# A change to a kernel

A Trainium2 kernel in Tile for eight cores. Each change is traced through the code before it is run; then its result is given, and at the end why.

## The inputs

From the reference program:

~~~python
D_MODEL = 1024
BATCH = 1
SEQ = 256
DEPTH = 1
SSM_WIDTH = D_MODEL // 2
SSM_GROUP = 16
SSM_GROUPS = SSM_WIDTH // SSM_GROUP
SSM_STATE = 64
DT_MIN = 1e-3
DT_MAX = 1e-1
ATTN_HEADS = 8
HEAD_DIM = 64
ATTN_WIDTH = ATTN_HEADS * HEAD_DIM
MOBA_BLOCK = 256
MOBA_TOPK = 3
Q_CHUNK = 16
D_FF = 4 * D_MODEL
RMS_EPS = 1e-6
NEG_INF = -1e30
IN_COLS = SSM_WIDTH + 3 * ATTN_WIDTH + 2 * D_MODEL
kernel_name = "hybrid_s5_moba_gated_block"
_drawn_inputs = setup_float32
def setup_float32(seed: int = 0) -> dict:
    key = jax.random.key(0)
    ks = jax.random.split(key, 24)
    f32 = jnp.float32
    def nrm(k, shape, scale):
        return jax.random.normal(k, shape, f32) * scale
    def gain(k):
        return 1.0 + 0.01 * jax.random.normal(k, (DEPTH, D_MODEL), f32)
    x = jax.random.normal(ks[0], (BATCH, SEQ, D_MODEL), f32)
    lam_re = -0.5 + 0.01 * jax.random.normal(ks[1], (DEPTH, SSM_GROUPS, SSM_STATE), f32)
    lam_im = (math.pi * jnp.arange(SSM_STATE, dtype=f32))[None, None, :] \
        + 0.01 * jax.random.normal(ks[2], (DEPTH, SSM_GROUPS, SSM_STATE), f32)
    log_dt = jax.random.uniform(ks[3], (DEPTH, SSM_GROUPS), f32,
                                minval=math.log(DT_MIN), maxval=math.log(DT_MAX))
    return {
        "x": x,
        "g_pre_mix": gain(ks[4]),
        "w_in": nrm(ks[5], (DEPTH, D_MODEL, IN_COLS), D_MODEL ** -0.5),
        "lam_re": lam_re,
        "lam_im": lam_im,
        "log_dt": log_dt,
        "b_re": nrm(ks[6], (DEPTH, SSM_GROUPS, SSM_STATE, SSM_GROUP), (2 * SSM_GROUP) ** -0.5),
        "b_im": nrm(ks[7], (DEPTH, SSM_GROUPS, SSM_STATE, SSM_GROUP), (2 * SSM_GROUP) ** -0.5),
        "c_re": nrm(ks[8], (DEPTH, SSM_GROUPS, SSM_GROUP, SSM_STATE), (2 * SSM_STATE) ** -0.5),
        "c_im": nrm(ks[9], (DEPTH, SSM_GROUPS, SSM_GROUP, SSM_STATE), (2 * SSM_STATE) ** -0.5),
        "d_skip": nrm(ks[10], (DEPTH, SSM_WIDTH), 1.0),
        "w_glu": nrm(ks[11], (DEPTH, SSM_WIDTH, SSM_WIDTH), SSM_WIDTH ** -0.5),
        "b_glu": nrm(ks[12], (DEPTH, SSM_WIDTH), 0.01),
        "w_branch_a": nrm(ks[13], (DEPTH, SSM_WIDTH, D_MODEL), SSM_WIDTH ** -0.5),
        "w_branch_b": nrm(ks[14], (DEPTH, ATTN_WIDTH, D_MODEL), ATTN_WIDTH ** -0.5),
        "w_out": nrm(ks[15], (DEPTH, D_MODEL, D_MODEL), D_MODEL ** -0.5),
        "g_post_mix": gain(ks[16]),
        "g_pre_ffn": gain(ks[17]),
        "w_ff1": nrm(ks[18], (DEPTH, D_MODEL, D_FF), D_MODEL ** -0.5),
        "w_ff2": nrm(ks[19], (DEPTH, D_FF, D_MODEL), D_FF ** -0.5),
        "g_post_ffn": gain(ks[20]),
    }
def setup_float32(seed=0):
    import zlib
    import numpy as np
    out = dict(_drawn_inputs(seed))
    spreads = {}
    factors = {'g_pre_mix': 5.971,
     'lam_re': 200.0,
     'b_glu': 62.422,
     'g_post_mix': 200.0,
     'g_pre_ffn': 200.0,
     'g_post_ffn': 200.0,
     'lam_im': 35.56,
     'log_dt': 40.056,
     'b_re': 50.28,
     'b_im': 50.416,
     'c_re': 50.008,
     'c_im': 49.168}
    for name, (base, spread) in spreads.items():
        noise = np.random.default_rng([zlib.crc32(name.encode()), seed]).standard_normal(out[name].shape)
        drawn = base * np.exp(spread * noise) if base else spread * noise
        out[name] = __import__('jax').numpy.asarray(drawn.astype(out[name].dtype))
    for name, factor in factors.items():
        out[name] = (out[name] * factor).astype(out[name].dtype)
    return out
def setup_inputs():
    return {k: jnp.asarray(v).astype(jnp.bfloat16) for k, v in setup_float32(0).items()}
~~~

## The kernel

This version passes the check below. Parts that the changes do not touch are left out, as marked.

~~~python
import math
import concourse.bass as bass
from concourse import mybir
ALL = ("core_a", "core_b", "hbm")
BF = mybir.dt.bfloat16
F32 = mybir.dt.float32
F32R = mybir.dt.float32r
I32 = mybir.dt.int32
OP = mybir.AluOpType
ACTF = mybir.ActivationFunctionType
GROUP = [list(range(8))]
NEG = -1e30
EPS = 1e-6
MAGIC = 12582912.0
TWO_PI = 6.2831849
def input_shard_spec():
    cols = (None, None, ALL)
    return {
        "lam_re": (None, ALL, None),
        "lam_im": (None, ALL, None),
        "log_dt": (None, ALL),
        "b_re": (None, ALL, None, None),
# ... lines 23 to 33 left out
def kernel(tc, ins, outs):
    nc = tc.nc
    V, A, G, T, SP = nc.vector, nc.scalar, nc.gpsimd, nc.tensor, nc.sync
# ... lines 37 to 42 left out
    ):
        def bank(shape, dtype=F32, name="bank"):
            return psp.tile(shape, dtype, name=name, tag="bank")
        def t(shape, dtype=F32, name="t"):
            return sb.tile(shape, dtype, name=name, tag=name)
        def bc(ap, axis, shape):
            return ap.unsqueeze(axis).to_broadcast(shape)
        xn = t([128, 2, 1024], BF, "xn")
# ... lines 51 to 55 left out
        bre = t([128, 2, 16], BF, "bre")
        bim = t([128, 2, 16], BF, "bim")
# ... lines 58 to 63 left out
        A.dma_start(out=li[:], in_=ins["lam_im"][0].rearrange("(i g) p -> (g p) i", g=2))
        A.dma_start(out=lr[:], in_=ins["lam_re"][0].rearrange("(i g) p -> (g p) i", g=2))
        G.dma_start(out=ldt4[:], in_=ins["log_dt"][0:1].to_broadcast([128, 4]))
        G.dma_start(out=gpre_b[:], in_=ins["g_pre_mix"][0].rearrange("(p f) -> p f", f=8))
# ... lines 68 to 70 left out
        wsv = t([128, 8, 2, 64], BF, "wsv")
# ... lines 72 to 74 left out
        dsk_b = t([64, 1], BF, "dsk_b")
# ... lines 76 to 86 left out
        wba = t([128, 4, 128], BF, "wba")
        SP.dma_start(out=wba[:], in_=ins["w_branch_a"][0].rearrange("(p f) n -> p f n", f=4))
        wo = t([128, 1024], BF, "wo")
# ... lines 90 to 112 left out
        warm = t([128, 512], BF, "warm")
        V.memset(warm[:], 0.0)
        warm_ps = pwp.tile([128, 512], F32, name="warm_ps")
        def warmup(n, cols=512):
            for _ in range(n):
                T.matmul(warm_ps[:, 0:cols], warm[:, 0:128], warm[:, 0:cols], start=True, stop=True)
        warmup(6)
        ident = t([128, 128], BF, "ident")
        V.memset(ident[:], 1.0)
        G.affine_select(ident[:], ident[:], [[-1, 128]], OP.is_equal, 0.0, base=0, channel_multiplier=1)
        mneg = t([128, 2], F32, "mneg")
# ... lines 124 to 126 left out
        hpi = t([128, 1], F32, "hpi")
        V.memset(hpi[:], math.pi / 2)
        pcol = t([128, 1], I32, "pcol")
        mv_i = t([128, 72], I32, "mv_i")
        krow = t([128, 256], I32, "krow")
# ... lines 132 to 135 left out
        mag = t([128, 5, 2], F32, "mag")
# ... lines 137 to 141 left out
        pw = t([128, 2, 576], BF, "pw")
# ... lines 143 to 145 left out
        ident_f = t([128, 128], F32, "ident_f")
        V.tensor_copy(ident_f[:], ident[:])
        qtok = t([128, 4], I32, "qtok")
        qtok_f = t([128, 4], F32, "qtok_f")
# ... lines 150 to 152 left out
        mv = t([128, 72], F32, "mv")
# ... lines 154 to 161 left out
        for g in range(2):
            V.tensor_copy(ldt[64 * g : 64 * g + 64, :], ldt4[64 * g : 64 * g + 64, g::2])
        def band(dst_name, src, width, msk):
            o_i = t([128, width], I32, dst_name + "_i")
            V.tensor_scalar(o_i[:], src, msk, None, op0=OP.bitwise_and)
            o_f = t([128, width], F32, dst_name)
            V.tensor_copy(o_f[:], o_i[:])
            return o_f
# ... lines 170 to 174 left out
        ctb = t([128, 2, 192], BF, "ctb")
        V.memset(ctb[:], 0.0)
        mask = t([128, 2, 256], BF, "mask")
# ... lines 178 to 195 left out
        thd = t([128, 2], F32, "thd")
        V.scalar_tensor_tensor(thd[:], li[:], 1 / (2 * math.pi), dt[:], OP.mult, OP.mult)
        lrd = t([128, 2], F32, "lrd")
        lid = t([128, 2], F32, "lid")
        V.tensor_mul(lrd[:], lr[:], rden[:])
        V.tensor_mul(lid[:], li[:], rden[:])
        ss = t([128, 2], F32, "ss")
        junk = t([128, 1024], BF, "junk")
        junk2 = t([128, 1024], BF, "junk2")
        A.activation(junk[:], xn[:, 0, :], ACTF.Square, accum_out=ss[:, 0:1])
        A.activation(junk2[:], xn[:, 1, :], ACTF.Square, accum_out=ss[:, 1:2])
        G.tensor_tensor(mag[:, 1, :], ecst[:], ld[:], OP.pow)
        S3 = [128, 2, 16]
        bl = t([128, 2, 2, 16], F32, "bl")
        tm = t([128, 2, 2, 16], F32, "tm")
        V.tensor_mul(bl[:, 0], bre[:], bc(lrd[:], 2, S3))
        V.tensor_mul(tm[:, 0], bim[:], bc(lid[:], 2, S3))
        arg = t([128, 2, 64], F32, "arg")
        V.tensor_mul(arg[:], bc(mv[:, 8:72], 1, [128, 2, 64]), bc(thd[:], 2, [128, 2, 64]))
        V.tensor_add(bl[:, 0], bl[:, 0], tm[:, 0])
        ms = t([128, 2], F32, "ms")
        V.tensor_scalar(ms[:], ss[:], 1.0 / 1024, EPS, op0=OP.mult, op1=OP.add)
        rstd = t([128, 2], F32, "rstd")
        G.tensor_tensor(rstd[:], ms[:], mneg[:], OP.pow)
        G.tensor_mul(bl[:, 1], bim[:], bc(lrd[:], 2, S3))
        G.tensor_mul(tm[:, 1], bre[:], bc(lid[:], 2, S3))
        G.tensor_sub(bl[:, 1], bl[:, 1], tm[:, 1])
        xpa = bank([128, 4, 256], BF, "xpa")
        xpb = bank([128, 4, 256], BF, "xpb")
        xpc = bank([128, 2, 256], BF, "xpc")
        xp = [xpa[:, k] for k in range(4)] + [xpb[:, k] for k in range(2)] + [xpc[:, k] for k in range(2)]
        for a in range(2):
            for k in (6, 7, 0, 1, 2, 3, 4, 5):
                T.transpose(xp[k][:, 128 * a : 128 * a + 128], xn[:, a, k::8], ident[:])
            if a == 0:
                warmup(1)
        trs = t([128, 2, 2, 8], F32, "trs")
        A.activation(trs[:, 0], args[:], ACTF.Sin, scale=TWO_PI)
        A.activation(trs[:, 1], aabs[:], ACTF.Sin, bias=hpi[:, 0:1], scale=-TWO_PI)
        xg = t([128, 8, 256], F32R, "xg")
        xh = t([128, 8, 256], BF, "xh")
        def x_out(dst, k, eng):
            if eng is A:
                A.activation(dst[:, k, :], xp[k], ACTF.Copy, scale=gpre[:, k : k + 1])
            else:
                V.tensor_scalar(dst[:, k, :], xp[k], gpre[:, k : k + 1], None, op0=OP.mult)
        for k in range(6):
            x_out(xh, k, A)
        rn2 = t([128, 2, 64], F32, "rn2")
        x_out(xh, 6, V)
        x_out(xh, 7, V)
        V.tensor_mul(mag[:, 2, :], mag[:, 1, :], mag[:, 1, :])
        V.tensor_scalar(rn2[:], arg[:], MAGIC, MAGIC, op0=OP.add, op1=OP.subtract)
        V.tensor_mul(mag[:, 3:5, :], mag[:, 1:3, :], bc(mag[:, 2, :], 1, [128, 2, 2]))
        ar = t([128, 2, 5], F32, "ar")
        ai = t([128, 2, 5], F32, "ai")
        wr = t([128, 2, 4], F32, "wr")
        wi = t([128, 2, 4], F32, "wi")
        magv = mag[:].rearrange("p m i -> p i m")
        V.tensor_mul(ar[:], magv, trs[:, 1, :, 0:5])
        V.tensor_mul(ai[:], magv, trs[:, 0, :, 0:5])
# ... lines 257 to 259 left out
        tq = [t(S16, F32, f"tq{j}") for j in range(4)]
        b_r, b_i = bc(bl[:, 0], 2, S16), bc(bl[:, 1], 2, S16)
        w_r, w_i = bc(wr[:], 3, S16), bc(wi[:], 3, S16)
        def blk(tile_, c, lo, hi, off, width):
            v = tile_[lo:hi, c, :].rearrange("p (i s) -> p i s", i=2)[:, :, 0:256]
            return v.rearrange("p i (m x) -> p i m x", m=4)[:, :, :, off : off + width]
        def p_half(c, eng):
            op = OP.subtract if c == 0 else OP.add
            p, q = tq[2 * c], tq[2 * c + 1]
            eng.tensor_tensor(p[:], w_r, (b_r, b_i)[c], OP.mult)
            eng.tensor_tensor(q[:], w_i, (b_i, b_r)[c], OP.mult)
            for g in range(2):
                lo, hi = 64 * g, 64 * g + 64
                eng.tensor_tensor(blk(pw, c, lo, hi, 16 * g, 16), p[lo:hi], q[lo:hi], op)
        p_half(1, G)
        p_half(0, V)
        V.tensor_sub(arg[:], arg[:], rn2[:])
        cexp = t([64, 2, 2, 64], BF, "cexp")
        for g in range(2):
            V.tensor_scalar(cexp[:, :, g, :], cnat[:], cmask[0:64, g : g + 1], None, op0=OP.mult)
        svrb = bank([128, 2, 256], F32, "svrb")
        sv_ps, rb_ps = svrb[:, 0], svrb[:, 1]
        pT = t([64, 2, 2, 4, 128], BF, "pT")
        pt_ps = [bank([64, 2, 4, 128], BF, f"pt_ps{c}") for c in range(2)]
        ct_ps = xpb[:, 3, 0:128].rearrange("p (c q) -> p c q", c=2)
        def p_transpose(c):
            for i in range(2):
                for m in range(4):
                    b0 = 256 * i + 64 * m
                    T.transpose(pt_ps[c][:, i, m, :], pw[:, c, b0 : b0 + 64], ident[:])
        def sv_mm(ks):
            for k in ks:
                T.matmul(sv_ps, wsv[:, k].rearrange("p q c -> p (q c)"), xh[:, k, :], start=(k == 6), stop=(k == 5))
        warmup(2)
        for a in range(2):
            T.matmul(
                rb_ps[:, 128 * a : 128 * a + 128],
                rstd[:, a : a + 1].to_broadcast([128, 128]),
                ident_f[:],
                start=True,
                stop=True,
            )
        warmup(2)
        sv_mm((6, 7, 0, 1, 2, 3))
        p_transpose(0)
        sv_mm((4, 5))
        p_transpose(1)
        for c in range(2):
            T.transpose(ct_ps[:, c, :], cexp[:, c].rearrange("p g q -> p (g q)"), ident[0:64, 0:64])
        rb = t([128, 256], F32, "rb")
        aabs2 = t([128, 2, 64], F32, "aabs2")
        cosb = t([128, 2, 64], F32, "cosb")
        sinb = t([128, 2, 64], F32, "sinb")
        A.copy(rb[:], rb_ps)
        A.activation(aabs2[:], arg[:], ACTF.Abs)
        A.copy(pT[:, 0], pt_ps[0][:])
        ct = t([128, 2, 2, 32], F32, "ct")
        A.copy(ct[:, 0].rearrange("p i h -> p (i h)"), ct_ps[:, 0])
        A.mul(ct[:, 1].rearrange("p i h -> p (i h)"), ct_ps[:, 1], -1.0)
        A.activation(cosb[:], aabs2[:], ACTF.Sin, bias=hpi[:, 0:1], scale=-TWO_PI)
        A.activation(sinb[:], arg[:], ACTF.Sin, scale=TWO_PI)
        x_out(xg, 6, V)
        x_out(xg, 7, V)
        ub = t([64, 256], BF, "ub")
        V.tensor_mul(ub[:], sv_ps[0:64, :], rb[0:64, :])
        V.tensor_copy(pT[:, 1], pt_ps[1][:])
        vvkw = bank([128, 512], F32, "vvkw")
        vv = vvkw[:, 0:256].rearrange("p (i c j) -> p i c j", i=2, c=2)
        kw_ps = vvkw[0:64, 256:512].rearrange("p (d n) -> p d n", d=4)
        for c in range(2):
            for i in range(2):
                for tau in range(4):
                    T.matmul(
                        vv[:, i, c, :],
                        pT[:, c, i, 3 - tau, :],
                        ub[:, 64 * tau : 64 * tau + 64],
                        start=(tau == 0),
                        stop=(tau == 3),
                    )
        for c in range(2):
            V.tensor_copy(ctb[:, c].rearrange("p (i s) -> p i s", i=2)[:, :, 0:32], ct[:, c])
        dsk = t([64, 1], F32, "dsk")
        V.tensor_copy(dsk[:], dsk_b[:])
        dskd = t([64, 64], BF, "dskd")
        V.tensor_scalar(dskd[:], ident_f[0:64, 0:64], dsk[:, 0:1], None, op0=OP.mult)
        for d in range(4):
            for j, (i, c) in enumerate(((0, 0), (0, 1), (1, 0), (1, 1))):
                T.matmul(
# ... lines 348 to 353 left out
            if d == 0:
                T.matmul(kw_ps[:, 0, :], ident[0:64, 0:64], dskd[:], start=False, stop=True)
        kw = t([64, 4, 64], BF, "kw")
        for k in range(4):
            x_out(xg, k, A)
        A.copy(kw[:], kw_ps)
        for k in range(4, 6):
            x_out(xg, k, A)
        wr32 = t([128, 8, 128], F32R, "wr32")
        A.copy(wr32[:], wqk[:].rearrange("p k q c -> p k (q c)"))
        A.preload_act_table(ACTF.Gelu_apprx_tanh)
        for c in range(2):
            G.tensor_copy(rt[:, :, c, 1:64], bc(mag[:, 4, :], 2, [128, 2, 63]))
        nai = t([128, 2, 4], F32, "nai")
        G.tensor_scalar(nai[:], ai[:, :, 1:5], -1.0, None, op0=OP.mult)
        S4 = [128, 2, 4, 32]
        c_r, c_n = bc(ct[:, 0], 2, S4), bc(ct[:, 1], 2, S4)
        a_r1, a_i1, a_n1 = bc(ar[:, :, 1:5], 3, S4), bc(ai[:, :, 1:5], 3, S4), bc(nai[:], 3, S4)
        tz = [t(S4, F32, f"tz{j}") for j in range(4)]
        G.tensor_mul(tz[0][:], a_r1, c_r)
        G.tensor_mul(tz[1][:], a_i1, c_n)
        G.tensor_add(blk(qw, 0, 0, 128, 0, 32), tz[0][:], tz[1][:])
        G.tensor_mul(tz[2][:], a_r1, c_n)
        G.tensor_mul(tz[3][:], a_n1, c_r)
        G.tensor_add(blk(qw, 1, 0, 128, 0, 32), tz[2][:], tz[3][:])
        for a in range(2):
            G.tensor_scalar(mask[:, a, :], krow[:], qtok_f[:, a : a + 1], NEG, op0=OP.is_gt, op1=OP.mult)
        prow = t([128, 128], I32, "prow")
        G.iota(prow[:], [[1, 128]], base=0, channel_multiplier=0)
        sq8 = t([128, 2], F32, "sq8")
        nsq8 = t([128, 2], F32, "nsq8")
        V.tensor_scalar(sq8[:], rstd[:], 0.125, None, op0=OP.mult)
        V.tensor_scalar(nsq8[:], rstd[:], -0.125, None, op0=OP.mult)
        t1 = t([128, 2, 2, 64], F32, "t1")
        t2 = t([128, 2, 2, 64], F32, "t2")
        V.tensor_mul(t1[:], vv, bc(cosb[:], 2, [128, 2, 2, 64]))
        V.tensor_mul(t2[:, :, 0, :], vv[:, :, 1, :], sinb[:])
        V.scalar_tensor_tensor(t2[:, :, 1, :], vv[:, :, 0, :], -1.0, sinb[:], OP.mult, OP.mult)
        V.tensor_add(t1[:], t1[:], t2[:])
        ws_ = t([128, 2, 2, 64], F32, "ws_")
        flat = lambda x: x[:].rearrange("p i c j -> p (i c j)")
        V.tensor_tensor_scan(flat(ws_), flat(rt), flat(t1), 0.0, OP.mult, OP.add)
        u1 = t([128, 2, 2, 64], F32, "u1")
        u2 = t([128, 2, 2, 64], F32, "u2")
        V.tensor_mul(u1[:], ws_[:], bc(cosb[:], 2, [128, 2, 2, 64]))
        V.tensor_mul(u2[:, :, 0, :], ws_[:, :, 1, :], sinb[:])
        V.scalar_tensor_tensor(u2[:, :, 1, :], ws_[:, :, 0, :], -1.0, sinb[:], OP.mult, OP.mult)
        V.tensor_sub(st[:, :, :, 1:65], u1[:], u2[:])
        qk_ps = bank([128, 256], F32, "qk_ps")
        for k in range(8):
            T.matmul(qk_ps[:], wr32[:, k, :], xg[:, k, :], start=(k == 0), stop=(k == 7))
        y_ps = bank([64, 256], F32, "y_ps")
        qf = t([64, 256], F32R, "qf")
        gt = []
        vT = t([64, 256], BF, "vT")
        A.copy(vT[:], svrb[64:128, 0, :])
        def gate_mm(q):
            g_ps = bank([128, 256], F32, "g_ps")
            for k in range(8):
                T.matmul(g_ps[:], wg[:, k, q, :], xh[:, k, :], start=(k == 0), stop=(k == 7))
            return g_ps
        def gate_scale(q, g_ps):
            gs = t([128, 256], F32, f"gs{q}")
            V.tensor_mul(gs[:], g_ps[:], rb[:])
            return gs
        def gate_act(q, gs):
            gh = t([128, 256], F32, f"gh{q}")
            A.activation(gh[:], gs[:], ACTF.Tanh, scale=0.5)
            gt.append(gh)
        for d in range(4):
            T.matmul(
                y_ps[:, 64 * d : 256],
                kw[:, d, :],
                ub[:, 0 : 256 - 64 * d],
                start=(d == 0),
                stop=True,
                skip_group_check=(d > 0),
            )
        g_ps0 = gate_mm(0)
        for tt in range(4):
            for i in range(2):
                for c in range(2):
                    T.matmul(
                        y_ps[:, 64 * tt : 64 * tt + 64],
                        qw[:, c, 256 * i + 64 * tt : 256 * i + 64 * tt + 64],
                        st[:, i, c, 0:64],
                        start=False,
                        stop=True,
                        skip_group_check=True,
                    )
        vall = t([128, 4, 256], BF, "vall")
        yball = t([128, 4, 256], BF, "yball")
        with tc.collective(replica_groups=GROUP, shared_outs=[vall[:], yball[:]], sems=2) as cc:
            rv, ry = cc.sems
            A.copy(qf[:], qk_ps[0:64, :])
            vs = t([64, 256], BF, "vs")
            A.activation(vs[:], y_ps[:], ACTF.Gelu_apprx_tanh)
            A.preload_act_table(ACTF.Exp)
            kf = t([64, 256], F32R, "kf")
            V.tensor_mul(kf[:], qk_ps[64:128, :], rb[64:128, :])
            pT_ps = bank([128, 2, 256], BF, "pT_ps")
            s_ps, pn = [], []
            for a in range(2):
                s_ps.append(bank([128, 256], F32, f"s_ps{a}"))
                T.matmul(s_ps[a][:], ident[:], mask[:, a], start=True, stop=False)
                T.matmul(s_ps[a][:], qf[:, 128 * a : 128 * a + 128], kf[:], start=False, stop=True)
            v_ps = bank([128, 2, 64], BF, "v_ps")
            for a in range(2):
                T.transpose(v_ps[:, a, :], vT[:, 128 * a : 128 * a + 128], ident[0:64, 0:64])
            vn = t([128, 2, 64], BF, "vn")
            g_ps1 = gate_mm(1)
            gs0 = gate_scale(0, g_ps0)
            gate_act(0, gs0)
            for a in range(2):
                mx = t([128, 1], F32, f"mx{a}")
                V.reduce_max(mx[:], s_ps[a][:], axis=mybir.AxisListType.X)
                nb = t([128, 1], F32, f"nb{a}")
                V.tensor_mul(nb[:], mx[:], nsq8[:, a : a + 1])
# ... lines 472 to 483 left out
            SP.dma_start(out=w2[:, 0:2, :], in_=w2s[:, 0:2, :])
            cc.wait_inc(rv, n, acquire=[vall[:]])
            ya = t([128, 4, 256], BF, "ya")
            def glu(fo):
                gl = bank([128, 256], F32, "gl")
                for f in range(4):
                    T.matmul(gl[:], wglu[:, f, fo::4], vall[:, f, :], start=(f == 0), stop=(f == 3))
                tg = t([128, 256], BF, f"tg{fo}")
                A.activation(tg[:], gl[:], ACTF.Tanh, bias=bgluh[:, fo : fo + 1], scale=0.5)
                return tg
            def glu_mul(fo, tg):
                V.scalar_tensor_tensor(ya[:, fo, :], tg[:], 1.0, vall[:, fo, :], OP.add, OP.mult)
            p124 = band("p124", pcol[:], 1, 124)
            r124 = band("r124", prow[:], 128, 124)
            bsum = t([128, 128], F32, "bsum")
            V.tensor_scalar(bsum[:], r124[:], p124[:, 0:1], None, op0=OP.is_equal)
            epsc = t([128, 2], F32, "epsc")
            V.memset(epsc[:, 0:1], EPS)
            for a in range(2):
                V.tensor_scalar(vn[:, a, :], v_ps[:, a, :], rstd[:, a : a + 1], None, op0=OP.mult)
            bgluh = t([128, 4], F32, "bgluh")
            V.tensor_scalar(bgluh[:], bglu_b[:], 0.5, None, op0=OP.mult)
            tgs = [None] * 4
            for a in range(2):
                tgs[a] = glu(a)
                pe, sm = pn[a]
                rs = t([128, 1], F32, f"rs{a}")
                V.reciprocal(rs[:], sm[:])
                pn_ = t([128, 256], BF, f"pn{a}")
                V.tensor_scalar(pn_[:], pe[:], rs[:, 0:1], None, op0=OP.mult)
                for kk in range(2):
                    T.transpose(pT_ps[:, kk, 128 * a : 128 * a + 128], pn_[:, 128 * kk : 128 * kk + 128], ident[:])
            glu_mul(0, tgs[0])
            pTs = t([128, 2, 256], BF, "pTs")
            V.tensor_copy(pTs[:], pT_ps[:])
            tgs[2] = glu(2)
            glu_mul(1, tgs[1])
            yb_ps = bank([64, 256], F32, "yb_ps")
            for kk in range(2):
                T.matmul(yb_ps[:], vn[:, kk, :], pTs[:, kk, :], start=(kk == 0), stop=(kk == 1))
            ybs = t([64, 256], BF, "ybs")
            A.copy(ybs[:], yb_ps[:])
            tgs[3] = glu(3)
            glu_mul(2, tgs[2])
            glu_mul(3, tgs[3])
            gs1 = gate_scale(1, g_ps1)
            gate_act(1, gs1)
            warmup(2)
            n = cc.remote_dma_broadcast_einops(
                yball[:], ybs[:], remote_sem=ry, repeat="R (q f) t -> S (R q) f t", sizes=dict(q=16, f=4)
            )
            cc.wait_inc(ry, n, acquire=[yball[:]])
        def products(name, lhs, rhs_list):
            banks = [[bank([128, 512], F32, f"{name}_{a}{h}") for h in range(2)] for a in range(2)]
            n_m = len(rhs_list)
            for a in range(2):
                for m in range(n_m):
                    for h in range(2):
                        T.matmul(
                            banks[a][h][:],
                            lhs(m)[:, 128 * a : 128 * a + 128],
                            rhs_list[m][:, 512 * h : 512 * h + 512],
                            start=(m == 0),
                            stop=(m == n_m - 1),
                        )
            return banks
        def scatter(cc, sem, part, banks, rcv, scale, after=None):
            n = 0
            for a in range(2):
                V.tensor_scalar(part[:, a, 0:512], banks[a][0][:], scale, None, op0=OP.mult)
                A.mul(part[:, a, 512:1024], banks[a][1][:], scale)
            for a in range(2):
                n += cc.remote_dma_broadcast_einops(
                    rcv[64 * a : 64 * a + 64],
                    part[:, a, :],
                    remote_sem=sem,
                    rearrange="R (S t) (q f) -> S (t q) R f",
                    sizes=dict(q=4, t=16),
                )
            if after is not None:
                after()
            cc.wait_inc(sem, n, acquire=[rcv[:]])
        def summed(rcv):
            s = bank([128, 256], F32, "sum_ps")
            for k in range(8):
                T.matmul(s[:], ident[:], rcv[:, k, :], start=(k == 0), stop=(k == 7))
            return s
        def mean_square(src, name, **kw_):
            jk = t([128, 256], BF, "jk_" + name)
            so = t([128, 1], F32, "so_" + name)
            A.activation(jk[:], src, ACTF.Square, accum_out=so[:, 0:1], **kw_)
            p = bank([128, 1], F32, "ms_ps")
            T.matmul(p[:], bsum[:], so[:], start=True, stop=True)
            return p
        def rsqrt(p, name):
            l = t([128, 1], F32, "l_" + name)
            A.activation(l[:], p[:], ACTF.Ln, bias=epsc[:, 0:1], scale=1.0 / 1024)
            r = t([128, 1], F32, "r_" + name)
            A.activation(r[:], l[:], ACTF.Exp, scale=-0.5)
            return r
        mrcv = t([128, 8, 256], BF, "mrcv")
        with tc.collective(replica_groups=GROUP, shared_outs=[mrcv[:]], sems=1) as cc:
            b_ps = bank([128, 256], F32, "b_ps")
            for f in range(4):
                T.matmul(b_ps[:], wbb[:, f, :], yball[:, f, :], start=(f == 0), stop=(f == 3))
            mb = t([128, 256], F32, "mb")
            V.scalar_tensor_tensor(mb[:], gt[1][:], 1.0, b_ps[:], OP.add, OP.mult)
            a_ps = bank([128, 256], F32, "a_ps")
            for f in range(4):
                T.matmul(a_ps[:], wba[:, f, :], ya[:, f, :], start=(f == 0), stop=(f == 3))
            mg = t([128, 256], F32, "mg")
            V.scalar_tensor_tensor(mg[:], gt[0][:], 1.0, a_ps[:], OP.add, OP.mult)
            mgb = t([128, 256], BF, "mgb")
            V.scalar_tensor_tensor(
                mgb[:].rearrange("p (j t) -> p t j", t=4),
                mb[:].rearrange("p (t j) -> p t j", t=4),
                2.0,
                mg[:].rearrange("p (t j) -> p t j", t=4),
                OP.mult,
                OP.add,
            )
            A.preload_act_table_set("natural_log_exp_and_others")
            warmup(2, 256)
            mpart = t([128, 2, 1024], BF, "mpart")
            banks = products("mx", lambda m: mgb, [wo])
            def last_load():
                G.memset(w2[0:1, 2, 0:1], 0.0)
                SP.dma_start(out=w2[:, 2:4, :], in_=w2s[:, 2:4, :])
            scatter(cc, cc.sems[0], mpart, banks, mrcv, 0.25, after=last_load)
            warmup(9)
        hall = t([128, 2, 8, 128], BF, "hall")
        with tc.collective(replica_groups=GROUP, shared_outs=[hall[:]], sems=2) as cc:
            M_ps = summed(mrcv)
            m_sq = mean_square(M_ps[:], "m")
            Mg = t([128, 256], F32, "Mg")
# ... lines 619 to 641 left out
            for b in range(2):
                cc.wait_inc(cc.sems[b], n[b], acquire=[hall[:, b]])
            warmup(5)
        frcv = t([128, 8, 256], BF, "frcv")
        with tc.collective(replica_groups=GROUP, shared_outs=[frcv[:]], sems=1) as cc:
# ... lines 647 to 652 left out
            f_ps = [bank([128, 256], F32, f"f_ps{m}") for m in range(4)]
            def ff1(b, m):
                for c in range(4):
                    rhs = hall[:, b].rearrange("p r (t c) -> p c r t", c=4)[:, c]
                    T.matmul(
                        f_ps[m][:],
                        w1[:, c, b, 128 * m : 128 * m + 128],
                        rhs,
                        start=(b == 0 and c == 0),
                        stop=(b == 1 and c == 3),
                    )
# ... lines 664 to 680 left out
        with tc.collective(replica_groups=GROUP, shared_outs=[oall[:]], sems=2) as cc:
# ... lines 682 to 696 left out
            for a in range(2):
                cc.wait_inc(cc.sems[a], n[a], acquire=[oall[64 * a : 64 * a + 64]])
        for a in range(2):
            eng = SP if a == 0 else A
# ... lines 701 to 704 left out
~~~

## The check

Each version is built for the chip and then run in the instruction-level simulator with its race detector on. The run must end, and the outputs must be finite and agree with the reference within bounds. A version can fail by a data race, a semaphore race, a deadlock, NaN or inf, wrong values, a read of memory that it has not written, or a refusal by the build. The simulator fills memory that was never written with NaN and refuses most reads of bytes that still belong to an earlier tile. Tile gives a tile its slot at its first write; tiles of one tag take their slots in the order in which the code first writes them, while other ready work may be reordered; a deadlock over slots is found when the kernel is built.

## Change 1, to the kernel above

~~~diff
--- before.py
+++ after.py
@@ -113,7 +113,7 @@
         warm = t([128, 512], BF, "warm")
         V.memset(warm[:], 0.0)
         warm_ps = pwp.tile([128, 512], F32, name="warm_ps")
-        def warmup(n, cols=512):
+        def warmup(n, cols=256):
             for _ in range(n):
                 T.matmul(warm_ps[:, 0:cols], warm[:, 0:128], warm[:, 0:cols], start=True, stop=True)
         warmup(6)
@@ -205,27 +205,31 @@
         A.activation(junk[:], xn[:, 0, :], ACTF.Square, accum_out=ss[:, 0:1])
         A.activation(junk2[:], xn[:, 1, :], ACTF.Square, accum_out=ss[:, 1:2])
         G.tensor_tensor(mag[:, 1, :], ecst[:], ld[:], OP.pow)
+        arg = t([128, 2, 64], F32, "arg")
+        rn2 = t([128, 2, 64], F32, "rn2")
+        ms = t([128, 2], F32, "ms")
+        V.tensor_scalar(ms[:], ss[:], 1.0 / 1024, EPS, op0=OP.mult, op1=OP.add)
+        rstd = t([128, 2], F32, "rstd")
+        G.tensor_tensor(rstd[:], ms[:], mneg[:], OP.pow)
+        G.tensor_mul(arg[:], bc(mv[:, 8:72], 1, [128, 2, 64]), bc(thd[:], 2, [128, 2, 64]))
+        G.tensor_scalar(rn2[:], arg[:], MAGIC, MAGIC, op0=OP.add, op1=OP.subtract)
         S3 = [128, 2, 16]
         bl = t([128, 2, 2, 16], F32, "bl")
         tm = t([128, 2, 2, 16], F32, "tm")
         V.tensor_mul(bl[:, 0], bre[:], bc(lrd[:], 2, S3))
         V.tensor_mul(tm[:, 0], bim[:], bc(lid[:], 2, S3))
-        arg = t([128, 2, 64], F32, "arg")
-        V.tensor_mul(arg[:], bc(mv[:, 8:72], 1, [128, 2, 64]), bc(thd[:], 2, [128, 2, 64]))
+        V.tensor_mul(bl[:, 1], bim[:], bc(lrd[:], 2, S3))
+        V.tensor_mul(tm[:, 1], bre[:], bc(lid[:], 2, S3))
+        V.tensor_mul(mag[:, 2, :], mag[:, 1, :], mag[:, 1, :])
         V.tensor_add(bl[:, 0], bl[:, 0], tm[:, 0])
-        ms = t([128, 2], F32, "ms")
-        V.tensor_scalar(ms[:], ss[:], 1.0 / 1024, EPS, op0=OP.mult, op1=OP.add)
-        rstd = t([128, 2], F32, "rstd")
-        G.tensor_tensor(rstd[:], ms[:], mneg[:], OP.pow)
-        G.tensor_mul(bl[:, 1], bim[:], bc(lrd[:], 2, S3))
-        G.tensor_mul(tm[:, 1], bre[:], bc(lid[:], 2, S3))
-        G.tensor_sub(bl[:, 1], bl[:, 1], tm[:, 1])
+        V.tensor_mul(mag[:, 3:5, :], mag[:, 1:3, :], bc(mag[:, 2, :], 1, [128, 2, 2]))
+        V.tensor_sub(bl[:, 1], bl[:, 1], tm[:, 1])
         xpa = bank([128, 4, 256], BF, "xpa")
         xpb = bank([128, 4, 256], BF, "xpb")
         xpc = bank([128, 2, 256], BF, "xpc")
         xp = [xpa[:, k] for k in range(4)] + [xpb[:, k] for k in range(2)] + [xpc[:, k] for k in range(2)]
         for a in range(2):
-            for k in (6, 7, 0, 1, 2, 3, 4, 5):
+            for k in range(8):
                 T.transpose(xp[k][:, 128 * a : 128 * a + 128], xn[:, a, k::8], ident[:])
             if a == 0:
                 warmup(1)
@@ -241,12 +245,6 @@
                 V.tensor_scalar(dst[:, k, :], xp[k], gpre[:, k : k + 1], None, op0=OP.mult)
         for k in range(6):
             x_out(xh, k, A)
-        rn2 = t([128, 2, 64], F32, "rn2")
-        x_out(xh, 6, V)
-        x_out(xh, 7, V)
-        V.tensor_mul(mag[:, 2, :], mag[:, 1, :], mag[:, 1, :])
-        V.tensor_scalar(rn2[:], arg[:], MAGIC, MAGIC, op0=OP.add, op1=OP.subtract)
-        V.tensor_mul(mag[:, 3:5, :], mag[:, 1:3, :], bc(mag[:, 2, :], 1, [128, 2, 2]))
         ar = t([128, 2, 5], F32, "ar")
         ai = t([128, 2, 5], F32, "ai")
         wr = t([128, 2, 4], F32, "wr")
@@ -263,22 +261,30 @@
         def blk(tile_, c, lo, hi, off, width):
             v = tile_[lo:hi, c, :].rearrange("p (i s) -> p i s", i=2)[:, :, 0:256]
             return v.rearrange("p i (m x) -> p i m x", m=4)[:, :, :, off : off + width]
-        def p_half(c, eng):
-            op = OP.subtract if c == 0 else OP.add
-            p, q = tq[2 * c], tq[2 * c + 1]
-            eng.tensor_tensor(p[:], w_r, (b_r, b_i)[c], OP.mult)
-            eng.tensor_tensor(q[:], w_i, (b_i, b_r)[c], OP.mult)
+        def p_prod(c, eng):
+            eng.tensor_tensor(tq[2 * c][:], w_r, (b_r, b_i)[c], OP.mult)
+            eng.tensor_tensor(tq[2 * c + 1][:], w_i, (b_i, b_r)[c], OP.mult)
+        def p_sum(c, eng):
             for g in range(2):
                 lo, hi = 64 * g, 64 * g + 64
-                eng.tensor_tensor(blk(pw, c, lo, hi, 16 * g, 16), p[lo:hi], q[lo:hi], op)
-        p_half(1, G)
-        p_half(0, V)
-        V.tensor_sub(arg[:], arg[:], rn2[:])
+                eng.tensor_tensor(
+                    blk(pw, c, lo, hi, 16 * g, 16),
+                    tq[2 * c][lo:hi],
+                    tq[2 * c + 1][lo:hi],
+                    OP.subtract if c == 0 else OP.add,
+                )
+        p_prod(1, G)
+        G.tensor_sub(arg[:], arg[:], rn2[:])
+        p_prod(0, V)
+        p_sum(0, V)
         cexp = t([64, 2, 2, 64], BF, "cexp")
+        x_out(xh, 6, V)
+        x_out(xh, 7, V)
+        p_sum(1, V)
         for g in range(2):
             V.tensor_scalar(cexp[:, :, g, :], cnat[:], cmask[0:64, g : g + 1], None, op0=OP.mult)
-        svrb = bank([128, 2, 256], F32, "svrb")
-        sv_ps, rb_ps = svrb[:, 0], svrb[:, 1]
+        sv_ps = bank([128, 256], F32, "sv_ps")
+        rb_ps = warm_ps[:, 256:512]
         pT = t([64, 2, 2, 4, 128], BF, "pT")
         pt_ps = [bank([64, 2, 4, 128], BF, f"pt_ps{c}") for c in range(2)]
         ct_ps = xpb[:, 3, 0:128].rearrange("p (c q) -> p c q", c=2)
@@ -289,8 +295,7 @@
                     T.transpose(pt_ps[c][:, i, m, :], pw[:, c, b0 : b0 + 64], ident[:])
         def sv_mm(ks):
             for k in ks:
-                T.matmul(sv_ps, wsv[:, k].rearrange("p q c -> p (q c)"), xh[:, k, :], start=(k == 6), stop=(k == 5))
-        warmup(2)
+                T.matmul(sv_ps[:], wsv[:, k].rearrange("p q c -> p (q c)"), xh[:, k, :], start=(k == 0), stop=(k == 7))
         for a in range(2):
             T.matmul(
                 rb_ps[:, 128 * a : 128 * a + 128],
@@ -299,34 +304,39 @@
                 start=True,
                 stop=True,
             )
-        warmup(2)
-        sv_mm((6, 7, 0, 1, 2, 3))
+        rb = t([128, 256], F32, "rb")
+        A.copy(rb[:], rb_ps)
+        sv_mm(range(6))
         p_transpose(0)
-        sv_mm((4, 5))
+        sv_mm((6, 7))
         p_transpose(1)
         for c in range(2):
             T.transpose(ct_ps[:, c, :], cexp[:, c].rearrange("p g q -> p (g q)"), ident[0:64, 0:64])
-        rb = t([128, 256], F32, "rb")
         aabs2 = t([128, 2, 64], F32, "aabs2")
         cosb = t([128, 2, 64], F32, "cosb")
         sinb = t([128, 2, 64], F32, "sinb")
-        A.copy(rb[:], rb_ps)
+        x_out(xg, 0, A)
         A.activation(aabs2[:], arg[:], ACTF.Abs)
+        A.activation(cosb[:], aabs2[:], ACTF.Sin, bias=hpi[:, 0:1], scale=-TWO_PI)
+        A.activation(sinb[:], arg[:], ACTF.Sin, scale=TWO_PI)
         A.copy(pT[:, 0], pt_ps[0][:])
         ct = t([128, 2, 2, 32], F32, "ct")
         A.copy(ct[:, 0].rearrange("p i h -> p (i h)"), ct_ps[:, 0])
         A.mul(ct[:, 1].rearrange("p i h -> p (i h)"), ct_ps[:, 1], -1.0)
-        A.activation(cosb[:], aabs2[:], ACTF.Sin, bias=hpi[:, 0:1], scale=-TWO_PI)
-        A.activation(sinb[:], arg[:], ACTF.Sin, scale=TWO_PI)
-        x_out(xg, 6, V)
-        x_out(xg, 7, V)
         ub = t([64, 256], BF, "ub")
+        dsk = t([64, 1], F32, "dsk")
+        dskd = t([64, 64], BF, "dskd")
         V.tensor_mul(ub[:], sv_ps[0:64, :], rb[0:64, :])
+        V.tensor_copy(dsk[:], dsk_b[:])
         V.tensor_copy(pT[:, 1], pt_ps[1][:])
+        V.tensor_scalar(dskd[:], ident_f[0:64, 0:64], dsk[:, 0:1], None, op0=OP.mult)
+        for c in range(2):
+            V.tensor_copy(ctb[:, c].rearrange("p (i s) -> p i s", i=2)[:, :, 0:32], ct[:, c])
         vvkw = bank([128, 512], F32, "vvkw")
         vv = vvkw[:, 0:256].rearrange("p (i c j) -> p i c j", i=2, c=2)
         kw_ps = vvkw[0:64, 256:512].rearrange("p (d n) -> p d n", d=4)
-        for c in range(2):
+        warmup(3, 256)
+        for c in (1, 0):
             for i in range(2):
                 for tau in range(4):
                     T.matmul(
@@ -336,12 +346,11 @@
                         start=(tau == 0),
                         stop=(tau == 3),
                     )
-        for c in range(2):
-            V.tensor_copy(ctb[:, c].rearrange("p (i s) -> p i s", i=2)[:, :, 0:32], ct[:, c])
-        dsk = t([64, 1], F32, "dsk")
-        V.tensor_copy(dsk[:], dsk_b[:])
-        dskd = t([64, 64], BF, "dskd")
-        V.tensor_scalar(dskd[:], ident_f[0:64, 0:64], dsk[:, 0:1], None, op0=OP.mult)
+        t1 = t([128, 2, 2, 64], F32, "t1")
+        t2 = t([128, 2, 2, 64], F32, "t2")
+        V.tensor_mul(t1[:], vv, bc(cosb[:], 2, [128, 2, 2, 64]))
+        V.tensor_mul(t2[:, :, 0, :], vv[:, :, 1, :], sinb[:])
+        V.scalar_tensor_tensor(t2[:, :, 1, :], vv[:, :, 0, :], -1.0, sinb[:], OP.mult, OP.mult)
         for d in range(4):
             for j, (i, c) in enumerate(((0, 0), (0, 1), (1, 0), (1, 1))):
                 T.matmul(
@@ -354,18 +363,22 @@
             if d == 0:
                 T.matmul(kw_ps[:, 0, :], ident[0:64, 0:64], dskd[:], start=False, stop=True)
         kw = t([64, 4, 64], BF, "kw")
-        for k in range(4):
+        for k in range(1, 4):
             x_out(xg, k, A)
+        x_out(xg, 4, A)
+        x_out(xg, 5, A)
         A.copy(kw[:], kw_ps)
-        for k in range(4, 6):
-            x_out(xg, k, A)
         wr32 = t([128, 8, 128], F32R, "wr32")
         A.copy(wr32[:], wqk[:].rearrange("p k q c -> p k (q c)"))
+        vT = t([64, 256], BF, "vT")
+        A.copy(vT[:], sv_ps[64:128, :])
         A.preload_act_table(ACTF.Gelu_apprx_tanh)
         for c in range(2):
             G.tensor_copy(rt[:, :, c, 1:64], bc(mag[:, 4, :], 2, [128, 2, 63]))
         nai = t([128, 2, 4], F32, "nai")
         G.tensor_scalar(nai[:], ai[:, :, 1:5], -1.0, None, op0=OP.mult)
+        prow = t([128, 128], I32, "prow")
+        G.iota(prow[:], [[1, 128]], base=0, channel_multiplier=0)
         S4 = [128, 2, 4, 32]
         c_r, c_n = bc(ct[:, 0], 2, S4), bc(ct[:, 1], 2, S4)
         a_r1, a_i1, a_n1 = bc(ar[:, :, 1:5], 3, S4), bc(ai[:, :, 1:5], 3, S4), bc(nai[:], 3, S4)
@@ -376,19 +389,8 @@
         G.tensor_mul(tz[2][:], a_r1, c_n)
         G.tensor_mul(tz[3][:], a_n1, c_r)
         G.tensor_add(blk(qw, 1, 0, 128, 0, 32), tz[2][:], tz[3][:])
-        for a in range(2):
-            G.tensor_scalar(mask[:, a, :], krow[:], qtok_f[:, a : a + 1], NEG, op0=OP.is_gt, op1=OP.mult)
-        prow = t([128, 128], I32, "prow")
-        G.iota(prow[:], [[1, 128]], base=0, channel_multiplier=0)
         sq8 = t([128, 2], F32, "sq8")
         nsq8 = t([128, 2], F32, "nsq8")
-        V.tensor_scalar(sq8[:], rstd[:], 0.125, None, op0=OP.mult)
-        V.tensor_scalar(nsq8[:], rstd[:], -0.125, None, op0=OP.mult)
-        t1 = t([128, 2, 2, 64], F32, "t1")
-        t2 = t([128, 2, 2, 64], F32, "t2")
-        V.tensor_mul(t1[:], vv, bc(cosb[:], 2, [128, 2, 2, 64]))
-        V.tensor_mul(t2[:, :, 0, :], vv[:, :, 1, :], sinb[:])
-        V.scalar_tensor_tensor(t2[:, :, 1, :], vv[:, :, 0, :], -1.0, sinb[:], OP.mult, OP.mult)
         V.tensor_add(t1[:], t1[:], t2[:])
         ws_ = t([128, 2, 2, 64], F32, "ws_")
         flat = lambda x: x[:].rearrange("p i c j -> p (i c j)")
@@ -399,14 +401,7 @@
         V.tensor_mul(u2[:, :, 0, :], ws_[:, :, 1, :], sinb[:])
         V.scalar_tensor_tensor(u2[:, :, 1, :], ws_[:, :, 0, :], -1.0, sinb[:], OP.mult, OP.mult)
         V.tensor_sub(st[:, :, :, 1:65], u1[:], u2[:])
-        qk_ps = bank([128, 256], F32, "qk_ps")
-        for k in range(8):
-            T.matmul(qk_ps[:], wr32[:, k, :], xg[:, k, :], start=(k == 0), stop=(k == 7))
-        y_ps = bank([64, 256], F32, "y_ps")
-        qf = t([64, 256], F32R, "qf")
         gt = []
-        vT = t([64, 256], BF, "vT")
-        A.copy(vT[:], svrb[64:128, 0, :])
         def gate_mm(q):
             g_ps = bank([128, 256], F32, "g_ps")
             for k in range(8):
@@ -420,6 +415,8 @@
             gh = t([128, 256], F32, f"gh{q}")
             A.activation(gh[:], gs[:], ACTF.Tanh, scale=0.5)
             gt.append(gh)
+        g_ps0 = gate_mm(0)
+        y_ps = bank([64, 256], F32, "y_ps")
         for d in range(4):
             T.matmul(
                 y_ps[:, 64 * d : 256],
@@ -429,7 +426,6 @@
                 stop=True,
                 skip_group_check=(d > 0),
             )
-        g_ps0 = gate_mm(0)
         for tt in range(4):
             for i in range(2):
                 for c in range(2):
@@ -441,28 +437,38 @@
                         stop=True,
                         skip_group_check=True,
                     )
+        qk_ps = bank([128, 256], F32, "qk_ps")
+        for k in range(8):
+            T.matmul(qk_ps[:], wr32[:, k, :], xg[:, k, :], start=(k == 0), stop=(k == 7))
         vall = t([128, 4, 256], BF, "vall")
         yball = t([128, 4, 256], BF, "yball")
         with tc.collective(replica_groups=GROUP, shared_outs=[vall[:], yball[:]], sems=2) as cc:
             rv, ry = cc.sems
-            A.copy(qf[:], qk_ps[0:64, :])
             vs = t([64, 256], BF, "vs")
             A.activation(vs[:], y_ps[:], ACTF.Gelu_apprx_tanh)
             A.preload_act_table(ACTF.Exp)
+            gs0 = gate_scale(0, g_ps0)
+            for a in range(2):
+                V.tensor_scalar(mask[:, a, :], krow[:], qtok_f[:, a : a + 1], NEG, op0=OP.is_gt, op1=OP.mult)
             kf = t([64, 256], F32R, "kf")
+            qf = t([64, 256], F32R, "qf")
             V.tensor_mul(kf[:], qk_ps[64:128, :], rb[64:128, :])
+            V.tensor_copy(qf[:], qk_ps[0:64, :])
+            V.tensor_scalar(sq8[:], rstd[:], 0.125, None, op0=OP.mult)
+            V.tensor_scalar(nsq8[:], rstd[:], -0.125, None, op0=OP.mult)
             pT_ps = bank([128, 2, 256], BF, "pT_ps")
+            v_ps = bank([128, 2, 64], BF, "v_ps")
             s_ps, pn = [], []
+            for a in range(2):
+                T.transpose(v_ps[:, a, :], vT[:, 128 * a : 128 * a + 128], ident[0:64, 0:64])
             for a in range(2):
                 s_ps.append(bank([128, 256], F32, f"s_ps{a}"))
                 T.matmul(s_ps[a][:], ident[:], mask[:, a], start=True, stop=False)
                 T.matmul(s_ps[a][:], qf[:, 128 * a : 128 * a + 128], kf[:], start=False, stop=True)
-            v_ps = bank([128, 2, 64], BF, "v_ps")
-            for a in range(2):
-                T.transpose(v_ps[:, a, :], vT[:, 128 * a : 128 * a + 128], ident[0:64, 0:64])
             vn = t([128, 2, 64], BF, "vn")
+            for a in range(2):
+                V.tensor_scalar(vn[:, a, :], v_ps[:, a, :], rstd[:, a : a + 1], None, op0=OP.mult)
             g_ps1 = gate_mm(1)
-            gs0 = gate_scale(0, g_ps0)
             gate_act(0, gs0)
             for a in range(2):
                 mx = t([128, 1], F32, f"mx{a}")
@@ -493,19 +499,12 @@
                 return tg
             def glu_mul(fo, tg):
                 V.scalar_tensor_tensor(ya[:, fo, :], tg[:], 1.0, vall[:, fo, :], OP.add, OP.mult)
-            p124 = band("p124", pcol[:], 1, 124)
-            r124 = band("r124", prow[:], 128, 124)
-            bsum = t([128, 128], F32, "bsum")
-            V.tensor_scalar(bsum[:], r124[:], p124[:, 0:1], None, op0=OP.is_equal)
-            epsc = t([128, 2], F32, "epsc")
-            V.memset(epsc[:, 0:1], EPS)
-            for a in range(2):
-                V.tensor_scalar(vn[:, a, :], v_ps[:, a, :], rstd[:, a : a + 1], None, op0=OP.mult)
             bgluh = t([128, 4], F32, "bgluh")
             V.tensor_scalar(bgluh[:], bglu_b[:], 0.5, None, op0=OP.mult)
             tgs = [None] * 4
-            for a in range(2):
-                tgs[a] = glu(a)
+            tgs[0] = glu(0)
+            tgs[1] = glu(1)
+            for a in range(2):
                 pe, sm = pn[a]
                 rs = t([128, 1], F32, f"rs{a}")
                 V.reciprocal(rs[:], sm[:])
@@ -513,25 +512,57 @@
                 V.tensor_scalar(pn_[:], pe[:], rs[:, 0:1], None, op0=OP.mult)
                 for kk in range(2):
                     T.transpose(pT_ps[:, kk, 128 * a : 128 * a + 128], pn_[:, 128 * kk : 128 * kk + 128], ident[:])
-            glu_mul(0, tgs[0])
             pTs = t([128, 2, 256], BF, "pTs")
             V.tensor_copy(pTs[:], pT_ps[:])
             tgs[2] = glu(2)
-            glu_mul(1, tgs[1])
+            glu_mul(0, tgs[0])
             yb_ps = bank([64, 256], F32, "yb_ps")
             for kk in range(2):
                 T.matmul(yb_ps[:], vn[:, kk, :], pTs[:, kk, :], start=(kk == 0), stop=(kk == 1))
             ybs = t([64, 256], BF, "ybs")
-            A.copy(ybs[:], yb_ps[:])
+            A.mul(ybs[:], yb_ps[:], 2.0)
             tgs[3] = glu(3)
-            glu_mul(2, tgs[2])
-            glu_mul(3, tgs[3])
+            for fo in range(1, 4):
+                glu_mul(fo, tgs[fo])
             gs1 = gate_scale(1, g_ps1)
             gate_act(1, gs1)
-            warmup(2)
+            A.preload_act_table_set("natural_log_exp_and_others")
+            a_ps = bank([128, 256], F32, "a_ps")
+            for f in range(4):
+                T.matmul(a_ps[:], wba[:, f, :], ya[:, f, :], start=(f == 0), stop=(f == 3))
+            def gated(gate, src, name):
+                m_ = t([128, 256], BF, name)
+                V.scalar_tensor_tensor(
+                    m_[:].rearrange("p (j t) -> p t j", t=4),
+                    gate[:].rearrange("p (t j) -> p t j", t=4),
+                    1.0,
+                    src[:].rearrange("p (t j) -> p t j", t=4),
+                    OP.add,
+                    OP.mult,
+                )
+                return m_
+            mga = gated(gt[0], a_ps, "mga")
             n = cc.remote_dma_broadcast_einops(
                 yball[:], ybs[:], remote_sem=ry, repeat="R (q f) t -> S (R q) f t", sizes=dict(q=16, f=4)
             )
+            mxb = [[bank([128, 512], F32, f"mx_{a}{h}") for h in range(2)] for a in range(2)]
+            def mix(src, last):
+                for a in range(2):
+                    for h in range(2):
+                        T.matmul(
+                            mxb[a][h][:],
+                            src[:, 128 * a : 128 * a + 128],
+                            wo[:, 512 * h : 512 * h + 512],
+                            start=not last,
+                            stop=last,
+                        )
+            mix(mga, False)
+            p124 = band("p124", pcol[:], 1, 124)
+            r124 = band("r124", prow[:], 128, 124)
+            bsum = t([128, 128], F32, "bsum")
+            V.tensor_scalar(bsum[:], r124[:], p124[:, 0:1], None, op0=OP.is_equal)
+            epsc = t([128, 2], F32, "epsc")
+            V.memset(epsc[:, 0:1], EPS)
             cc.wait_inc(ry, n, acquire=[yball[:]])
         def products(name, lhs, rhs_list):
             banks = [[bank([128, 512], F32, f"{name}_{a}{h}") for h in range(2)] for a in range(2)]
@@ -586,30 +617,14 @@
             b_ps = bank([128, 256], F32, "b_ps")
             for f in range(4):
                 T.matmul(b_ps[:], wbb[:, f, :], yball[:, f, :], start=(f == 0), stop=(f == 3))
-            mb = t([128, 256], F32, "mb")
-            V.scalar_tensor_tensor(mb[:], gt[1][:], 1.0, b_ps[:], OP.add, OP.mult)
-            a_ps = bank([128, 256], F32, "a_ps")
-            for f in range(4):
-                T.matmul(a_ps[:], wba[:, f, :], ya[:, f, :], start=(f == 0), stop=(f == 3))
-            mg = t([128, 256], F32, "mg")
-            V.scalar_tensor_tensor(mg[:], gt[0][:], 1.0, a_ps[:], OP.add, OP.mult)
-            mgb = t([128, 256], BF, "mgb")
-            V.scalar_tensor_tensor(
-                mgb[:].rearrange("p (j t) -> p t j", t=4),
-                mb[:].rearrange("p (t j) -> p t j", t=4),
-                2.0,
-                mg[:].rearrange("p (t j) -> p t j", t=4),
-                OP.mult,
-                OP.add,
-            )
-            A.preload_act_table_set("natural_log_exp_and_others")
+            mgb = gated(gt[1], b_ps, "mgb")
             warmup(2, 256)
+            mix(mgb, True)
             mpart = t([128, 2, 1024], BF, "mpart")
-            banks = products("mx", lambda m: mgb, [wo])
             def last_load():
                 G.memset(w2[0:1, 2, 0:1], 0.0)
                 SP.dma_start(out=w2[:, 2:4, :], in_=w2s[:, 2:4, :])
-            scatter(cc, cc.sems[0], mpart, banks, mrcv, 0.25, after=last_load)
+            scatter(cc, cc.sems[0], mpart, mxb, mrcv, 0.25, after=last_load)
             warmup(9)
         hall = t([128, 2, 8, 128], BF, "hall")
         with tc.collective(replica_groups=GROUP, shared_outs=[hall[:]], sems=2) as cc:
~~~

### Trace

1. Hunks, in order.
 - a) `warmup` default width 512 becomes 256; bank of `warm_ps`.
 - b) `arg`, `rn2` move to GpSimd; `bl[:, 1]` moves to Vector; `mag` rows 2 to 4 move earlier; transposes run k = 0..7.
 - c) the late `rn2`, `xh` 6 and 7 and `mag` lines are removed.
 - d) `p_half` splits into `p_prod` and `p_sum`; `xh` 6 and 7 reappear; `svrb` becomes `sv_ps`; `rb_ps` becomes `warm_ps[:, 256:512]`.
 - e) `sv_mm` flags are 0 and 7, and two warmups go.
 - f) `rb`, `cosb`, `sinb`, `x_out(xg, 0, A)` move up; `x_out(xg, 6, V)` and `x_out(xg, 7, V)` are removed; `dsk`, `dskd`, `ctb` move up; `vv` runs c = 1, 0.
 - g) `t1`, `t2` precede the `kw_ps` matmuls.
 - h) `xg` 1..5 are written by Scalar; `vT` and `prow` move.
 - i) `mask`, `sq8`, `nsq8` move; `g_ps0`, `y_ps`, `qk_ps` are reordered.
 - j) First collective: `qf` on Vector, `v_ps` and `vn` earlier, `ybs` doubled, `a_ps`, `mga` and half of the output product moved in.
 - k) Second collective: `mgb` from `gated`, and `mix(mgb, True)` replaces `products`.

2. Does `warmup` touch `rb_ps`? `warm_ps[:, 0:cols]` with 256 covers columns 0..255, and `rb_ps` is 256..511, so the data are disjoint in one 2 KiB bank. The Trainium skill's PSUM page says a start clears the bits of the whole bank, not its data. Each `rb_ps` matmul has `start=True, stop=True`, so no partial sum is lost. `A.copy(rb[:], rb_ps)` shares the bank with TensorE writes such as `warmup(3, 256)`, but both are accesses of one tile, `warm_ps`, whose same-bank pairs across engines are serialized. Closed on the printed lines.

3. Arithmetic of hunk b. `bl[:, 0] = bre*lrd + bim*lid`, and `bl[:, 1] = bim*lrd - bre*lid`, as before. `mag[:, 2]` is the square of row 1, written before `mag[:, 3:5]` reads rows 1, 2 and 2. `ms` reads `ss` after both Square activations. All operands of the new GpSimd instructions (`mv`, `thd`, `arg`, `rn2`) lie in SBUF, which GpSimd may read. `arg` is reduced by `G.tensor_sub(arg[:], arg[:], rn2[:])` ahead of the Abs and Sin reads.

4. `p_prod(1, G)` fills `tq[2]` and `tq[3]`; `p_sum(1, V)` adds them, and c = 0 subtracts `tq[1]` from `tq[0]`. Both write blocks of `pw` at offset 16g, each in its own half `c`, before `p_transpose`. The signs agree with the removed `p_half`.

5. Is `xh` complete? k = 0..5 come from `for k in range(6): x_out(xh, k, A)`, and 6 and 7 from the re-added `x_out(xh, 6, V)` and `x_out(xh, 7, V)`. `sv_mm(range(6))` opens at k = 0 and `sv_mm((6, 7))` closes at k = 7. Between them `p_transpose(0)` writes `pt_ps`, another tile and so another bank; the open `sv_ps` group keeps its bits.

6. Is `xg` complete? The writers printed after the change are `x_out(xg, 0, A)`, then `for k in range(1, 4): x_out(xg, k, A)` for 1, 2, 3, then `x_out(xg, 4, A)` and `x_out(xg, 5, A)`. That is 0..5. Before the change, 6 and 7 came from `x_out(xg, 6, V)` and `x_out(xg, 7, V)`, after `sinb`. Hunk f deletes both. The similar added lines in hunk d have the destination `xh`, not `xg`, so they write another tile.

7. Could an unseen line write them? `xg` is created by `xg = t([128, 8, 256], F32R, "xg")`, in printed code, without a memset after it. Between that line and the reader the unprinted stretches are 257 to 259, next to the `S16` and weight setup, and 348 to 353, which sit inside the open `T.matmul(` call of the `kw_ps` loop. The original wrote slices 6 and 7 by the two removed lines, and the hunk's 39 new lines, counted, contain no replacement. No printed writer is left.

8. The reader: `T.matmul(qk_ps[:], wr32[:, k, :], xg[:, k, :], start=(k == 0), stop=(k == 7))` for k in range(8). Trip 0 reads columns 0..255, written by Scalar. Trip 5 reads 1280..1535, written. Trip 6 reads `xg[:, 6, :]`, 1536..1791 of each partition, 1 KiB that nothing has written. Trip 7 does the same with 1792..2047. The tile has its slot from the write of slice 0, so the read is inside its own tile, but those bytes hold the fill of never-written memory. No dependency on those bytes holds the matmul back, since they have no writer to wait for.

9. If the read were let through, the NaN fill would go into every element of `qk_ps`, then `kf` and `qf`, the scores, and the output. The unwritten read comes first.

10. Does the build stop earlier through bank slots? The number of `bank` slots is in unprinted lines; with `warm_ps` in its own pool at most seven of eight remain. First writes run: `xpa`, `xpb`, `xpc`, `sv_ps`, two `pt_ps`, `vvkw` (seven); then `g_ps0`, `y_ps`, `qk_ps`, `v_ps`, two `s_ps`, `g_ps1`. `g_ps0` can take a slot once, say, `pt_ps[0]` has been copied to `pT`, a copy that does not depend on it. `gl` can take the slot of `y_ps`, `g_ps0` or `qk_ps`, which are read by `vs`, `gs0`, `kf` and `qf` ahead of it. No cycle appears in printed order at seven.

11. The four `mxb` banks live across the collective boundary. `b_ps` then needs one more, five in all, while `a_ps` ends at `mga`. The `mxb` groups use `start=not last` and `stop=last`: the first mix starts, the second adds, each in its own bank. No other matmul starts in those banks meanwhile.

12. Hunk g: `t1` and `t2` now read `vv` before TensorE writes `kw_ps` in the same tile `vvkw`; the reads need `cosb` and `sinb`, issued earlier on Scalar with no dependence on `kw_ps`. This closes without a cycle.

13. Scale of the branches: the old sum was 2·(g1+1)·b + (g0+1)·a. Now `A.mul(ybs[:], yb_ps[:], 2.0)` carries the 2 and `wo` is applied to both parts separately. The sum is equal up to bf16 rounding. `epsc` and `bsum` are still written before `mean_square` and `rsqrt` read them.

14. Weighing: everything but step 6 closes on printed lines. Slices 6 and 7 of `xg` have a reader and no writer, on every schedule. The forecast is a failure at the trip-6 matmul into `qk_ps`, as a read of memory never written; NaN in the values would be only its consequence.

Verdict before the run: it reads memory that it has not written, or goes out of bounds (chance of passing: 3 in 100).

### Result

The version read memory that it had not written, or went out of bounds.

~~~text
concourse.bass_interp.WorkerFailure: Worker process crashed during simulation: 1 (exit code 1), 2 (exit code 1), 3 (exit code 1), 4 (exit code 1), 5 (exit code 1), 6 (exit code 1), 7 (exit code 1), 8 (exit code 1)
Worker 1 raised RuntimeError: Attempt to read data for sbuf tensor xg_289 (id: 73) accessed memory that's uninitialized
(The other workers' errors are in this exception's `raised`, and on stderr.)
~~~

## Trying a fix

Steps 6 to 8 found this: the message's `xg_289` (id 73, raised by worker 1, all eight workers crashing) is `xg`, whose slices 6 and 7 lost their writers. The repair restores both Vector writes ahead of `ub`, their former place, before `qk_ps` reads them.

~~~diff
--- before.py
+++ after.py
@@ -324,4 +324,6 @@
         A.copy(ct[:, 0].rearrange("p i h -> p (i h)"), ct_ps[:, 0])
         A.mul(ct[:, 1].rearrange("p i h -> p (i h)"), ct_ps[:, 1], -1.0)
+        x_out(xg, 6, V)
+        x_out(xg, 7, V)
         ub = t([64, 256], BF, "ub")
         dsk = t([64, 1], F32, "dsk")
~~~

All eight slices of `xg` then have a writer before the `qk_ps` group, which waits for them. The sources `xp[6]` and `xp[7]` still stand in `xpc`, and no new tile or bank is asked for; `xpc` is only held until these two reads, which need nothing later from TensorE. The remaining risk is a second fault in the moved lines, such as the four `mxb` banks crossing the collective boundary; steps 10 to 13 close those on the printed lines. Chance of passing: 88 in 100.

The patched version passed the check.

The run confirms that slices 6 and 7 of `xg` were the fault; no chip ran the patched version. The patch cures it and gives up no part of the change; a later place ahead of the `qk_ps` matmuls would also do by the code. The forecast is wrong in "steps 10 to 13 close those on the printed lines": step 10 rests on the number of `bank` slots, which is in left-out lines. No run tested the other hunks alone.

## Why change 1 failed

The rule, that memory must be written before it is read, comes from the check and the message. Before the change, `x_out(xg, 6, V)` and `x_out(xg, 7, V)` kept it, just ahead of `ub`: they completed the eight slices that the `qk_ps` group reads.

A chip would be harmed: the accumulation over k would add products of leftover SBUF bytes to the query and key sums (not run).

The trace in hindsight. Steps 6 to 8 decided it: writers 0..5, readers 0..7.

Step 7 is false in "39 new lines, counted": the hunk headed `-299,34 +304,39` has 39 lines on its new side, context included; 15 are added. Its conclusion stands. Step 7 also leans on lines 257 to 259 and 348 to 353 being unable to write `xg`; the message settles that for at least one slice.

Step 10 worked with exactly seven `bank` slots, though the printed lines bound the number only from above; the pool lines are left out. The simulation started, so no slot deadlock was found at build, which the patched version, with the same order of first writes to the banks, bears out. Step 14 is therefore false in "everything but step 6 closes on printed lines", since step 10 rests on pool lines that are not printed. Step 1 is false in "two warmups go" under e: the hunk with the new `sv_mm` flags removes one, and the next hunk removes the other. The conclusions of steps 2, 11 and 13 are borne out for the simulator by the patched version's pass.

To carry over. When a change moves, splits or removes per-slice writes of a tile, list the slice indices written under that tile's own name and compare them with the range the reader's loop covers; a moved call with a different destination, here `xh` for `xg`, does not count.
